# A change to a kernel

A Trainium2 kernel in raw Bass for eight cores. Each change is traced through the code before it is run; then its result is given, and at the end why.

## The inputs

From the reference program:

~~~python
D_MODEL = 1024
BATCH = 8
SEQ = 2048
DEPTH = 1
PLE_DIM = 256
D_FF = 2816
CONV_CH = 512
CONV_K = 3
SSM_WIDTH = 512
SSM_GROUP = 16
SSM_GROUPS = SSM_WIDTH // SSM_GROUP
SSM_STATE = 64
ALPHA = (2.0 * DEPTH) ** 0.25
BETA = (8.0 * DEPTH) ** -0.25
LN_EPS = 1e-5
IN_COLS = 3 * CONV_CH + SSM_WIDTH + 2 * D_MODEL
def setup_inputs(seed: int = 0) -> dict:
    key = jax.random.key(seed)
    ks = jax.random.split(key, 40)
    f32 = jnp.float32
    nrm = lambda k, shape, s: (jax.random.normal(k, shape, f32) * s)
    L = DEPTH
    def gain(k):
        return 1.0 + nrm(k, (L, D_MODEL), 0.01)
    def bias(k, n=D_MODEL):
        return nrm(k, (L, n), 0.01)
    n_idx = jnp.arange(SSM_STATE, dtype=f32)
    lam_re = -0.5 + nrm(ks[20], (L, SSM_GROUPS, SSM_STATE), 0.01)
    lam_im = math.pi * n_idx[None, None, :] + nrm(ks[21], (L, SSM_GROUPS, SSM_STATE), 0.01)
    log_step = jax.random.uniform(ks[22], (L, SSM_GROUPS), f32,
                                  math.log(0.001), math.log(0.1))
    return {
        "x": jax.random.normal(ks[0], (BATCH, SEQ, D_MODEL), f32),
        "p": jax.random.normal(ks[1], (DEPTH, BATCH, SEQ, PLE_DIM), f32),
        "ffn1_w_in": nrm(ks[2], (L, D_MODEL, 2 * D_FF), D_MODEL ** -0.5),
        "ffn1_w_out": nrm(ks[3], (L, D_FF, D_MODEL), BETA * D_FF ** -0.5),
        "ln1_g": gain(ks[4]),
        "ln1_b": bias(ks[5]),
        "mix_w_in": nrm(ks[6], (L, D_MODEL, IN_COLS), D_MODEL ** -0.5),
        "conv_w": nrm(ks[7], (L, CONV_K, CONV_CH), CONV_K ** -0.5),
        "conv_b": bias(ks[8], CONV_CH),
        "conv_w_out": nrm(ks[9], (L, CONV_CH, D_MODEL), BETA * CONV_CH ** -0.5),
        "ssm_lam_re": lam_re,
        "ssm_lam_im": lam_im,
        "ssm_log_step": log_step,
        "ssm_b_re": nrm(ks[23], (L, SSM_GROUPS, SSM_STATE, SSM_GROUP), (2.0 * SSM_GROUP) ** -0.5),
        "ssm_b_im": nrm(ks[24], (L, SSM_GROUPS, SSM_STATE, SSM_GROUP), (2.0 * SSM_GROUP) ** -0.5),
        "ssm_c_re": nrm(ks[25], (L, SSM_GROUPS, SSM_GROUP, SSM_STATE), (2.0 * SSM_STATE) ** -0.5),
        "ssm_c_im": nrm(ks[26], (L, SSM_GROUPS, SSM_GROUP, SSM_STATE), (2.0 * SSM_STATE) ** -0.5),
        "ssm_d": nrm(ks[27], (L, SSM_GROUPS, SSM_GROUP), 1.0),
        "ssm_w_glu": nrm(ks[28], (L, SSM_WIDTH, 2 * D_MODEL), BETA * SSM_WIDTH ** -0.5),
        "mix_w_out": nrm(ks[29], (L, D_MODEL, D_MODEL), BETA * D_MODEL ** -0.5),
        "ln2_g": gain(ks[10]),
        "ln2_b": bias(ks[11]),
        "ffn2_w_in": nrm(ks[12], (L, D_MODEL, 2 * D_FF), D_MODEL ** -0.5),
        "ffn2_w_out": nrm(ks[13], (L, D_FF, D_MODEL), BETA * D_FF ** -0.5),
        "ln3_g": gain(ks[14]),
        "ln3_b": bias(ks[15]),
        "ple_w_in": nrm(ks[16], (L, PLE_DIM, D_MODEL), BETA * PLE_DIM ** -0.5),
        "ple_w_gate": nrm(ks[17], (L, D_MODEL, D_MODEL), D_MODEL ** -0.5),
        "ln4_g": gain(ks[18]),
        "ln4_b": bias(ks[19]),
    }
~~~

## The kernel

This version passes the check below. Parts that the changes do not touch are left out, as marked.

~~~python
import math
from contextlib import ExitStack
import numpy as np
import concourse.bass as bass
import concourse.mybir as mybir
from concourse.bass_utils import run_bass_kernel_spmd
F32 = mybir.dt.float32
BF16 = mybir.dt.bfloat16
U8 = mybir.dt.uint8
AF = mybir.ActivationFunctionType
ALU = mybir.AluOpType
D = 1024
SEQ = 2048
DFF = 2816
NF = DFF // 128
NJ = NF // 2
PLE = 256
# ... lines 18 to 27 stand in the diff
KB = 1024
def chunk_of(k):
    return [i for i, (a, b) in enumerate(WCH) if a <= k < b][0]
def mixer_order():
    def cc(ct):
        return [("cc", ct, th) for th in range(2)]
    def cb(ct):
        return [("cb", ct, th) for th in range(2)]
    def gx(ft):
        return [("gx", ft, th) for th in range(2)]
    def gc(ft):
        return [("gc", ft, th) for th in range(2)]
    def su(a, b):
        return [("su", s) for s in range(a, b)]
    def half(th):
# ... lines 43 to 67 stand in the diff
            if s > 0:
# ... lines 69 to 81 stand in the diff
        embed_at = {3: (0,), 4: (1,), 5: (2, 3), 6: (4,), 7: (5, 6)}
        for s in range(8):
            out.append(("o", m, 1, s))
            if s > 0:
# ... lines 86 to 92 stand in the diff
def banks_of_uses():
    out, last, seen, b = {}, {}, [0] * 8, 0
    for k in psum_order():
        n = 1 if k[0] in ONE_BANK or k[0] == "gc" and k[2] < PRE else 2
        if b + n > 8:
            b = 0
        out[k] = (b, seen[b], [p for p in {last[i]: 0 for i in range(b, b + n) if i in last}])
        seen[b] += 1
        last.update((i, k) for i in range(b, b + n))
        b = (b + n) % 8
    return out
BANKS = banks_of_uses()
def weight_order():
    out = []
    for m in range(2):
# ... lines 108 to 112 left out
        out += [(("cc", m, 0), c), (("su", m), a), (("cb", m), b), (("cc", m, 1), c)]
        out += [(("gc", m, 0), a), (("gc", m, 1), c), (("gc", m, 2), b), (("gc", m, 3), a)]
        out += [(("gs", m, 1), b), (("gs", m, 0), a), (("gs", m, 2), c), (("gs", m, 3), b)]
        out += [(("f", m, 1, j), (a, b, c)[j % 3]) for j in range(NJ)]
        out += [(("pg", m, 0), c), (("pg", m, 1), b)]
# ... lines 118 to 122 left out
def last_use_of_weights(key):
# ... lines 124 to 127 left out
    if key[0] == "su":
        return ("su", key[1], 7)
    if key[0] == "cb":
        return ("cb", key[1], 3, 1)
    if key[0] == "gc":
        return ("gc", key[1], 2 * key[2] + 1, 1)
    if key[0] == "gs":
        return ("ga", key[1], 2 * key[2] + 1, 1)
    return ("pg", key[1], 7)
LN_SEQ = [{"o": (k[1], 2 * k[-2]), "mo": (k[1], 1), "pe": (k[1], 3)}[k[0]] + (k[-1],)
          for k in psum_order() if k[0] in ("o", "mo", "pe")]
LN_N = {k: i for i, k in enumerate(LN_SEQ)}
def tile_no(m, ln, s):
    return LN_N[m, ln, s]
def build_program():
# ... lines 143 to 145 left out
        return nc.dram_tensor(name, list(shape), F32, kind="ExternalInput").ap()
# ... lines 147 to 150 left out
    wo_d = [din("ffn%d_w_out" % i, (128, NF, D)) for i in (1, 2)]
    lng_d = [din("ln%d_g" % i, (1, D)) for i in range(1, 5)]
    lnb_d = [din("ln%d_b" % i, (1, D)) for i in range(1, 5)]
# ... lines 154 to 167 left out
    OFF = {}
# ... lines 169 to 185 left out
    def misc(shape, dtype=F32):
        nonlocal mo
        n = 1
        for s in shape:
            n *= s
        v = view(mo, dtype, shape)
        mo = (mo + n * (4 if dtype == F32 else 2) + 63) // 64 * 64
        return v
# ... lines 194 to 197 left out
    H = view(R1o, BF16, [NF, 1024])
    WOUT = view(R2o, BF16, [NF, 1024])
    WS = [view(OFF["R3"] + 8 * KB * i, BF16, [4096]) for i in range(3)] + [view(R2o + 36 * KB, BF16, [4096])]
    WS8 = [w.rearrange("p (k c) -> p k c", k=8) for w in WS]
    TOEP = view(OFF["S5C"], BF16, [32, 128])
    PT = view(OFF["S5C"] + 8 * KB, BF16, [32, 2, 64])
    QB = view(OFF["S5C"] + 16 * KB, BF16, [16, 2, 128])
    CSP = view(OFF["S5C"], F32, [2, 16, 129])
    IDF = misc([128])
    IDB = misc([128], BF16)
    XBo = mo
    MASK4 = misc([512])
    PWR = misc([2, 16, 8])
    mo = max(mo, XBo + 4 * KB)
    XB = [view(XBo + 2 * KB * i, BF16, [1024]) for i in range(2)]
    CW = misc([4, 4])
    VH = misc([2, 4, 2])
    SC = misc([16, 2])
    RHO = misc([16])
    P128 = misc([2, 16])
    CT = misc([2, 16, 2])
    DSK = misc([32])
    LNS = [misc([6]) for _ in range(2)]
    HALFPI = misc([1])
    ZZ1o = mo
    SM = misc([22, 16])
    PW = misc([2, 16, 9])
    mo = ZZ1o + 4160
    TO = mo
    TMPA = [misc([512]) for _ in range(2)]
    EPS4 = misc([1])
    EPS1 = misc([1])
    EPS16 = misc([1])
    MHALF = misc([1])
    assert mo <= OFF["MISC"] + 16000
    GBs = view(OFF["GB"], F32, [6, 16, 16])
    PN = view(OFF["X"], F32, [16, 2, 128])
    QN = view(OFF["X"] + 16 * KB, F32, [16, 2, 128])
    PNB = view(OFF["X"] + 16 * KB, BF16, [16, 2, 128])
    TMASK = view(OFF["X"] + 24 * KB, F32, [2, 4, 128])
    TA = view(R2o, F32, [16, 128])
    (LR, LI, LS, DT, AA, TH, MAG, ZR, ZI, T1, T2, T3, T4,
     AR, DEN, WR, WI, ER, NI, IR, II) = [SM[:, i, :] for i in range(21)]
    CS = view(R1o, F32, [2, 16, 128])
    SU4 = view(R1o + 16 * KB, BF16, [32, 8, 16])
    UT = view(R1o + 24 * KB, BF16, [32, 128])
    V = view(R1o + 32 * KB, F32, [16, 2, 128])
    TR = [view(R1o + 48 * KB + 4 * KB * i, F32, [4, 2, 128]) for i in range(2)]
    SBF = view(R1o + 56 * KB, BF16, [16, 2, 128])
# ... lines 247 to 256 left out
    HF = view(R1o, F32, [NF, 512])
    WPI, PTT = [H[:, 6:22, 128 * i:128 * i + 128].rearrange("p (k a) c -> p k a c", k=2) for i in range(2)]
    GB4 = [HF[:, 6:22, 64 * i:64 * i + 64] for i in (2, 3)]
    EEp = [view(ZZ1o, F32, [16, 64]), HF[:, 6:22, 256:320]]
# ... lines 261 to 263 left out
    PSALL = es.enter_context(nc.psum_tensor("psall", [128, 4096], F32))
    def bank(key, h=0):
        b = BANKS[key][0] + h
        return PSALL[:, 512 * b:512 * b + 512]
    def pair(key):
        b = BANKS[key][0]
        return PSALL[:, 512 * b:512 * b + 1024]
# ... lines 271 to 304 left out
    s_sbf = sem("sbf_done")
    s_silu = sem("silu_done")
    s_sig = sem("sigmoid_done")
    s_conv = sem("conv_done")
    s_z0 = sem("conv_first_term")
    def full(eng, key):
        eng.wait_ge(s_full, PSN[key] + 1)
    def free(ins, key):
        ins.then_inc(s_free[BANKS[key][0]], 1)
    def wait_freed(eng, key):
        eng.wait_ge(s_free[BANKS[key][0]], BANKS[key][1] + 1)
    x_v = x_d.rearrange("(m c s) d -> m c s d", m=2, s=8)
# ... lines 317 to 323 stand in the diff
        sp.wait_ge(s_pw, 1)
        sp.dma_start(out=cs_d, in_=CSP[:, :, :, 0:128]).then_inc(s_cs[0], 16)
        for m in range(2):
            for ln in range(3):
                if ln == 1:
                    if m == 0:
                        sp.wait_ge(s_cs[0], 16)
                    full(sp, ("o", m, 0, 7))
                    sp.dma_start(out=CS, in_=cs_d).then_inc(s_cs[1], 16)
                if ln == 1:
                    sp.wait_ge(s_tm, 16 * m + 4)
                elif ln == 2:
                    sp.wait_ge(s_y, tile_no(m, 1, 7) + 1)
                elif m == 1:
                    sp.wait_ge(s_y, tile_no(0, 2, 7) + 1)
                else:
                    sp.wait_ge(s_ptdv, 2)
                sp.dma_start(out=GB[:, 0, :], in_=lng_d[ln][0].partition_broadcast(128)).then_inc(s_gb, 16)
                sp.dma_start(out=GB[:, 1, :], in_=lnb_d[ln][0].partition_broadcast(128)).then_inc(s_gb, 16)
                if ln == 0:
                    if m == 0:
                        wait_freed(sp, ("tp", 3))
                    else:
                        full(sp, ("f", 1, 0, 8, 0))
                    for s in range(8):
                        if m == 1:
                            sp.wait_ge(s_out[s], 16)
                        sp.dma_start(out=X[:, s, :], in_=x_v[m, :, s, :]).then_inc(s_x[s], 16)
            for i, src in enumerate((lng_d[3], lnb_d[3])):
                full(sp, ("o", m, 1, 2 + i))
                sp.dma_start(out=GB4[i], in_=src[0].partition_broadcast(128).rearrange("p (a b) -> p a b", a=16)
                             ).then_inc(s_gb4, 16)
            for s in range(8):
                a = 0
                if m == 1 and s == 7:
                    a = 512
                    sp.wait_ge(s_last, 1)
                    sp.dma_start(out=o_v[m, :, s, 0:a], in_=X[:, s, 0:a]).then_inc(s_out[s], 16)
                sp.wait_ge(s_y, tile_no(m, 3, s) + 1)
                sp.dma_start(out=o_v[m, :, s, a:1024], in_=X[:, s, a:1024]).then_inc(s_out[s], 16)
        for s in range(8):
            sp.wait_ge(s_out[s], 32 if s < 7 else 48)
    def pool_program(pool):
        def load_f(m, st, j, halves=(0, 1)):
# ... lines 368 to 374 left out
        def load(key, src):
# ... lines 376 to 378 left out
            n = 3072 if key[0] == "gc" else 4096
            pool.dma_start(out=WS[i][:, 0:n], in_=src).then_inc(s_ws[i], 16)
# ... lines 381 to 383 left out
        def load_xt(m, th, a=0, b=512):
            pool.dma_start(out=XT[:, :, th * 512 + a:th * 512 + b],
                           in_=xt_d[m, th].rearrange("p (k c) -> p k c", k=8)[:, :, a:b]).then_inc(s_xt[th], 16)
        def rstd(m, ln, s):
            n = tile_no(m, ln, s)
# ... lines 389 to 392 left out
        for h, s_half in enumerate((s_xt[0], s_xt_k)):
# ... lines 394 to 405 left out
        for m in range(2):
            for st in range(2):
# ... lines 408 to 422 left out
                if st == 0:
                    load(("cc", m, 0), mcc_d[0])
                    load(("su", m), msu_d)
# ... lines 426 to 429 left out
                    for q in range(4):
                        load(("gc", m, q), mgc_d[q])
                    load(("gs", m, 1), mgs_d[1])
                    load(("gs", m, 0), mgs_d[0])
                    pool.wait_ge(s_sbf, 4 * m + 4)
# ... lines 435 to 441 left out
            for hf in range(2):
                load(("pg", m, hf), pwg_d[hf])
            if m == 0:
                load_f(1, 0, 0)
            for _, ln, s in [k for k in LN_SEQ if k[0] == m and k[1] >= 2]:
                if ln == 2 and s == 0:
                    full(pool, ("o", m, 1, 0))
                    pool.dma_start(out=WPI, in_=pwi_d.rearrange("p (k a c) -> p k a c", k=2, a=8)).then_inc(s_wpi, 16)
                if ln == 2 and s == 1:
                    full(pool, ("o", m, 1, 1))
                    pool.dma_start(out=PTT, in_=pt_d[m].rearrange("p (k a c) -> p k a c", k=2, a=8)).then_inc(s_p, 16)
                if m == 0 and ln == 2 and s == 7:
                    full(pool, ("o", 0, 1, 7))
                    load_f(1, 0, 1)
                if m == 0 and ln == 3 and s == 3:
                    full(pool, ("pg", 0, 3))
                    load_xt(1, 0)
                if m == 0 and ln == 3 and s == 6:
                    full(pool, ("pg", 0, 6))
                    load_xt(1, 1, 0, 384)
                if m == 0 and ln == 3 and s == 7:
                    full(pool, ("pg", 0, 7))
# ... lines 464 to 466 left out
                rstd(m, ln, s)
    def pe_program(pe):
# ... lines 469 to 477 left out
        def transposes(m, ln, s):
            key = ("t", m, ln, s)
            pe.wait_ge(s_xb, 24 * m + 8 * (ln - 1) + s + 1)
            take(key)
            psb = bank(key).bitcast(BF16)
# ... lines 483 to 485 left out
        def ffn_unit(m, st, f, th):
# ... lines 487 to 497 left out
            for h in range(2):
                for k in range(8):
                    if (m, st, f, th, h, k) == (0, 0, 0, 0, 0, 4):
                        pe.wait_ge(s_xt_k, 16)
                    ins = pe.matmul(bank(key, h), lhsT=w[:, k, 128 * h:128 * h + 128], rhs=XT[:, k, th * 512:(th + 1) * 512],
                                    start=k == 0, stop=k == 7)
            ins.then_inc(s_full, 1)
        def ffn_out(m, st, s):
            key = ("o", m, st, s)
            take(key)
            for h in range(2):
                for k in range(NF):
# ... lines 510 to 513 left out
                    ins = pe.matmul(bank(key, h), lhsT=H[:, k, s * 128:(s + 1) * 128],
                                    rhs=WOUT[:, k, h * 512:(h + 1) * 512], start=k == 0, stop=k == NF - 1)
            ins.then_inc(s_full, 1)
        def tables_pt(q):
# ... lines 518 to 522 left out
            for i in range(8):
                gp, ri = 4 * q + i // 2, i % 2
                ins = pe.transpose(pair(("pt", q))[:, i * 128:(i + 1) * 128], PN[:, gp, ri, :], IDF)
            ins.then_inc(s_full, 1)
        def tables_tp(q):
# ... lines 528 to 530 left out
            for par in range(2):
                sl = slice(par * 64, (par + 1) * 64)
                for gpl in range(4):
                    gp = 4 * q + gpl
                    for ri in range(2):
                        ins = pe.matmul(bank(("tp", q), par)[:, gpl * 128:(gpl + 1) * 128], lhsT=PNB[sl, gp, ri, :],
                                        rhs=QB[sl, gp, ri, :], start=ri == 0, stop=ri == 1)
            ins.then_inc(s_full, 1)
        def mixer_use(m, key):
            kind, full_key = key[0], (key[0], m) + key[1:]
            b0 = bank(full_key, 0)
            b1 = bank(full_key, 1) if kind not in ONE_BANK and not (kind == "gc" and key[1] < PRE) else b0
            if kind == "su":
                s = key[1]
                w = WS8[weights(("su", m))]
# ... lines 546 to 550 left out
            elif kind == "cc":
# ... lines 552 to 557 left out
                for h in range(2):
                    c0 = 256 * h + (ct % 2) * 128
                    for k in range(8):
                        ins = pe.matmul(bank(full_key, h), lhsT=w[:, k, c0:c0 + 128],
# ... lines 562 to 569 left out
            elif kind == "ut":
                q = key[1]
                if q == 0:
                    for s in range(4, 8):
                        wait_freed(pe, ("su", m, s))
# ... lines 575 to 579 left out
            elif kind == "e":
# ... lines 581 to 583 left out
                for gpl in range(4):
                    for par in range(2):
                        g = 2 * (4 * q + gpl) + par
                        for ri in range(2):
                            c0 = gpl * 256 + ri * 128
                            ins = pe.matmul(pair(full_key)[par * 64:(par + 1) * 64, c0:c0 + 128],
                                            lhsT=PT[:, g, ri, :], rhs=UT[:, g, :], start=True, stop=True)
            elif kind == "gx":
                ft, th = key[1:]
                w = WS[weights(("gc", m, ft // 2))][:, 1536 * (ft % 2):1536 * (ft % 2) + 1024]
# ... lines 594 to 598 left out
            elif kind == "gc":
                ft, th = key[1:]
                hs = slice(th * 512, (th + 1) * 512)
                w = WS[weights(("gc", m, ft // 2))][:, 1536 * (ft % 2):1536 * (ft % 2) + 1536]
                wgc = w[:, 0:1024].rearrange("p (k c) -> p k c", k=8)
                wco = w[:, 1024:1536].rearrange("p (k c) -> p k c", k=4)
                if ft == 0 and th == 0:
                    for i in range(4):
                        wait_freed(pe, ("cb", m, 2 + i // 2, i % 2))
                take(full_key)
                if ft >= PRE:
                    for k in range(8):
                        pe.matmul(b0, lhsT=wgc[:, k, :], rhs=XT[:, k, hs], start=k == 0, stop=k == 7)
                for k in range(4):
                    ins = pe.matmul(b1, lhsT=wco[:, k, :], rhs=CBZ[:, k, hs], start=k == 0, stop=k == 3)
            elif kind == "y":
# ... lines 615 to 629 stand in the diff
                wait_freed(pe, ("y", m, kt))
                take(full_key)
                psb = b0.bitcast(BF16)
                for t in range(8):
                    ins = pe.transpose(psb[:, t * 128:(t + 1) * 128], STM[:, t, kt * 128:(kt + 1) * 128], IDB)
            elif kind == "gs":
                ft, th = key[1:]
                hs = slice(th * 512, (th + 1) * 512)
                w = WS[weights(("gs", m, ft // 2))][:, 2048 * (ft % 2):2048 * (ft % 2) + 2048]
                wgs = w[:, 0:1024].rearrange("p (k c) -> p k c", k=8)
                wgb = w[:, 1536:2048].rearrange("p (k c) -> p k c", k=4)
                take(full_key)
                for k in range(8):
                    pe.matmul(b0, lhsT=wgs[:, k, :], rhs=XT[:, k, hs], start=k == 0, stop=k == 7)
                if (ft, th) == MERGE[0]:
                    for kt in range(4):
                        wait_freed(pe, ("st", m, kt))
                for k in range(4):
                    ins = pe.matmul(b1, lhsT=wgb[:, k, :], rhs=ST_[:, k, hs], start=k == 0, stop=k == 3)
            else:
                ft, th = key[1:]
                hs = slice(th * 512, (th + 1) * 512)
# ... lines 652 to 657 left out
        def mix_out(m, s):
# ... lines 659 to 664 left out
            for h in range(2):
                for k in range(8):
                    ins = pe.matmul(bank(key, h), lhsT=MG[:, k, s * 128:(s + 1) * 128],
                                    rhs=WMO[:, k, h * 512:(h + 1) * 512], start=k == 0, stop=k == 7)
            ins.then_inc(s_full, 1)
        def gate(m, s):
            key = ("pg", m, s)
            sl = [weights(("pg", m, 0)), weights(("pg", m, 1))]
            wait_freed(pe, ("t", m, 3, s))
            take(key)
            for hf in range(2):
                for k in range(8):
                    ins = pe.matmul(bank(key, hf), lhsT=XT[:, k, s * 128:(s + 1) * 128],
                                    rhs=WS8[sl[hf]][:, k, :], start=k == 0, stop=k == 7)
            ins.then_inc(s_full, 1)
        def embed(m, s):
            key = ("pe", m, s)
            if s == 0:
                pe.wait_ge(s_p, 16 * (m + 1))
                pe.wait_ge(s_wpi, 16 * (m + 1))
            take(key)
            for hf in range(2):
                for kt in range(2):
                    ins = pe.matmul(bank(key, hf).rearrange("p (a c) -> p a c", a=4), lhsT=PTT[:, kt, s, :],
                                    rhs=WPI[:, kt, 4 * hf:4 * hf + 4, :], start=kt == 0, stop=kt == 1)
            ins.then_inc(s_full, 1)
        for key in psum_order():
# ... lines 692 to 704 left out
            elif kind == "pg":
                gate(*key[1:])
            elif kind == "pe":
                embed(*key[1:])
            else:
                mixer_use(key[1], (kind,) + key[2:])
    def act_program(act):
        def evac_t(m, ln, s):
            key = ("t", m, ln, s)
            full(act, key)
            free(act.activation(out=XT[:, :, s * 128:(s + 1) * 128],
                                in_=bank(key).bitcast(BF16).rearrange("p (a b) -> p a b", a=8), func=AF.Copy), key)
        def square(m, l, s, src_key):
            n = tile_no(m, l, s)
            if src_key is None:
                act.wait_ge(s_z4, 8 * m + s + 1)
            else:
                wait_freed(act, src_key)
            if s >= 2 and l in (0, 2):
                full(act, ("t", m, l + 1, s - 2))
            x, unused = X[:, s, :], JUNK if l == 1 else XB[s % 2]
            if l == 3:
                x, unused = x.rearrange("p (a b) -> p a b", a=16), EEp[s % 2]
            act.activation(out=unused, in_=x, func=AF.Square, accum_out=LNS[n % 2][:, 4:5]).then_inc(s_sq, 1)
        def cast(m, l, s):
            n = tile_no(m, l, s)
            act.wait_ge(s_y, n + 1)
            act.activation(out=XB[s % 2], in_=X[:, s, :], func=AF.Copy).then_inc(s_xb, 1)
        def tables_pt(q):
# ... lines 734 to 737 left out
            for i in range(4):
                gp = 4 * q + i
                ins = act.activation(out=PT[:, 2 * gp:2 * gp + 2, :, :],
                                     in_=pair(key)[:, i * 256:(i + 1) * 256].rearrange(
                                         "p (ri par n) -> p par ri n", ri=2, par=2), func=AF.Copy)
            free(ins, key)
        def tables_cast(i):
            if i < 2:
                act.wait_ge(s_ptdv, 2)
                act.activation(out=QB[:, 8 * i:8 * i + 8], in_=QN[:, 8 * i:8 * i + 8], func=AF.Copy).then_inc(s_ptan, 1)
            else:
                act.wait_ge(s_ptan, 4)
                for h in range(2):
# ... lines 751 to 757 stand in the diff
            if m == 0 and st == 0 and u == 2:
                act.wait_ge(s_v, 2)
                act.activation(out=MAG, in_=AA, func=AF.Exp)
                act.activation(out=RHO, in_=AA, func=AF.Exp, scale=8.0)
                act.activation(out=ER, in_=AA, func=AF.Exp, scale=-8.0)
                act.activation(out=ZI, in_=TH, func=AF.Sin, scale=1.0 / 32)
                act.activation(out=ZR, in_=TH, func=AF.Sin, scale=1.0 / 32, bias=HALFPI).then_inc(s_ptan, 1)
# ... lines 765 to 771 stand in the diff
        def mixer_use(m, key):
            kind, full_key = key[0], (key[0], m) + key[1:]
            b0 = bank(full_key, 0)
            b1 = bank(full_key, 1) if kind not in ONE_BANK and not (kind == "gc" and key[1] < PRE) else b0
            if kind == "su":
                full(act, full_key)
                free(act.activation(out=SU4[:, :, key[1], :], in_=b0.rearrange("p (g j) -> p g j", g=32),
                                    func=AF.Copy), full_key)
            elif kind == "cc":
                ct, th = key[1:]
                full(act, full_key)
# ... lines 783 to 801 left out
            elif kind == "ut":
                q = key[1]
                full(act, full_key)
                free(act.activation(out=UT[:, 8 * q:8 * q + 8, :].rearrange("p a b -> p (a b)"),
                                    in_=b0.bitcast(BF16), func=AF.Copy), full_key)
            elif kind == "gx":
# ... lines 808 to 813 left out
            elif kind == "gc" and key[1] >= PRE:
                ft, th = key[1:]
                full(act, full_key)
                wait_freed(act, ("cc", m, 3, th) if ft == PRE else ("gc", m, ft - 1, th))
                act.activation(out=TMPA[th], in_=b0, func=AF.Tanh, scale=0.5).then_inc(s_sig, 1)
            elif kind == "y":
                q = key[1]
                full(act, full_key)
                if q == 0:
                    act.wait_ge(s_sbf, 4 * m + 4)
                for par in range(2):
                    ins = act.activation(
                        out=STM[:, :, 128 * q:128 * q + 128].rearrange("p t (g two i) -> p two g t i", two=2, i=16)[:, par],
                        in_=bank(full_key, par).rearrange("p (g t i) -> p g t i", g=4, t=8),
# ... lines 828 to 834 left out
            elif kind == "gs":
# ... lines 836 to 839 left out
                free(act.activation(out=MT[u % 2], in_=pair(full_key).rearrange("p (a b) -> p a b", a=2),
                                    func=AF.Tanh, scale=0.5), full_key)
        def gate(m, s):
            key = ("pg", m, s)
            full(act, key)
            if s >= 2:
                act.wait_ge(s_z4, 8 * m + s - 1)
                act.wait_ge(s_sq, tile_no(m, 3, s - 2) + 1)
            free(act.activation(out=EEp[s % 2], in_=pair(key).rearrange("p (a b) -> p a b", a=16), func=AF.Sigmoid), key)
        act.wait_ge(s_const, 2)
        for key in psum_order():
# ... lines 851 to 854 left out
                tables_pt(key[1])
            elif kind == "o":
                m, st, s = key[1:]
                square(m, 2 * st, s, key)
                if s == 0:
                    cast(m, 2 * st, 0)
            elif kind == "t":
                m, ln, s = key[1:]
                evac_t(m, ln, s)
                if ln == 2:
                    if s < 4:
# ... lines 866 to 876 stand in the diff
                    square(m, 1, s, key)
# ... lines 878 to 885 stand in the diff
    def dve_program(dve):
        nv = 0
        def chain(ins):
            nonlocal nv
            ins.then_inc(s_v, 1)
            nv += 1
            dve.wait_ge(s_v, nv)
        def tt(o, a, b, op):
            chain(dve.tensor_tensor(o, a, b, op))
        def ts(o, a, s1, s2, op0, op1=None):
            if s2 is None:
                chain(dve.tensor_scalar(o, a, s1, None, op0))
            else:
# ... lines 899 to 905 stand in the diff
            if l == 3:
                x = x.rearrange("p (a b) -> p a b", a=16)
            gain, t = (GB[:, 0, :], T_LN[l][s % 2]) if l < 3 else (GB4[0], x)
            if l == 0:
                dve.wait_ge(s_x[s], 16 * (m + 1))
            if src_key is not None:
                full(dve, src_key)
            ins = dve.scalar_tensor_tensor(out=x, in0=x, scalar=scal, in1=src, op0=ALU.mult,
                                           op1=ALU.add, accum_out=st[:, 0:1])
            if src_key is None:
                ins.then_inc(s_z4, 1)
                dve.wait_ge(s_z4, 8 * m + s + 1)
            else:
                free(ins, src_key)
                wait_freed(dve, src_key)
            ts(st[:, 1:2], st[:, 0:1], -1.0 / 1024, None, ALU.mult)
            chain(dve.scalar_tensor_tensor(out=st[:, 2:3], in0=st[:, 1:2], scalar=st[:, 1:2], in1=eps, op0=ALU.mult,
                                           op1=ALU.subtract))
            def variance():
# ... lines 925 to 938 stand in the diff
            dve.wait_ge(s_rstd, n + 1)
            x = X[:, s, :]
            if l == 3:
                x = x.rearrange("p (a b) -> p a b", a=16)
            bias, t = (GB[:, 1, :], T_LN[l][s % 2]) if l < 3 else (GB4[1], x)
            if (m, l, s) == (1, 3, 7):
                dve.scalar_tensor_tensor(out=x[:, 0:8], in0=t[:, 0:8], scalar=LNS[n % 2][:, 5:6], in1=bias[:, 0:8],
                                         op0=ALU.mult, op1=ALU.add).then_inc(s_last, 1)
                x, t, bias = x[:, 8:16], t[:, 8:16], bias[:, 8:16]
            dve.scalar_tensor_tensor(out=x, in0=t, scalar=LNS[n % 2][:, 5:6], in1=bias,
                                     op0=ALU.mult, op1=ALU.add).then_inc(s_y, 1)
        def prologue():
# ... lines 951 to 953 left out
            yield
            dve.wait_ge(s_ptan, 2)
            def square(n):
                for _ in range(n):
                    tt(T1, ZR, ZR, ALU.mult)
                    tt(T2, ZI, ZI, ALU.mult)
                    tt(T3, ZR, ZI, ALU.mult)
                    tt(ZR, T1, T2, ALU.subtract)
                    ts(ZI, T3, 2.0, None, ALU.mult)
# ... lines 963 to 982 left out
            for _ in range(2):
                square(2)
                yield
            square(1)
# ... lines 987 to 989 left out
            yield
# ... lines 991 to 993 left out
            yield
            doubling(PW, 2, TA[:, :, 0:2])
            yield
            doubling(PW, 4, TA[:, :, 0:4])
            yield
            for k in range(8):
                cp(PWR[:, :, :, 7 - k], PW[:, :, :, k])
            yield
            square(2)
            yield
            square(1)
            unit_length()
            yield
# ... lines 1007 to 1011 left out
            yield
            for n in (2, 4, 8, 16):
                doubling(CSP, n, TA[:, :, 0:n])
                yield
            doubling(CSP, 32, TA[:, :, 0:32])
            yield
            doubling(CSP, 64, TA[:, :, 0:64])
            dve.tensor_copy(P128, CSP[:, :, :, 128]).then_inc(s_pw, 1)
            yield
# ... lines 1021 to 1028 left out
            yield
# ... lines 1030 to 1041 left out
            yield
            cmul(BBr, BBi, Bre, Bim, wide(WR), wide(WI), TAs, TAs)
            yield
            def v4(ap):
                return ap.rearrange("p g (s j) -> p g s j", s=8)
            def pw_b(pw, ri):
                return pw[:, ri, :, :].unsqueeze(3).broadcast_to([128, 16, 8, 16])
# ... lines 1049 to 1052 left out
            TA4 = v4(TA)
            PWQ = PW[:, :, :, 1:9]
            tt(PNr, pw_b(PWR, 0), bc_b(BBr), ALU.mult)
            yield
            tt(TA4, pw_b(PWR, 1), bc_b(BBi), ALU.mult)
            yield
            tt(PNr, PNr, TA4, ALU.subtract)
            yield
            tt(PNi, pw_b(PWR, 0), bc_b(BBi), ALU.mult)
            yield
            tt(TA4, pw_b(PWR, 1), bc_b(BBr), ALU.mult)
# ... lines 1064 to 1069 stand in the diff
            yield
            tt(TA4, pw_b(PWQ, 1), bc_b(BBi), ALU.mult)
            yield
            tt(QNr, QNr, TA4, ALU.subtract)
            yield
            tt(QNi, pw_b(PWQ, 1), bc_b(BBr), ALU.mult)
            yield
            tt(TA4, pw_b(PWQ, 0), bc_b(BBi), ALU.mult)
            yield
            dve.scalar_tensor_tensor(out=QNi, in0=QNi, scalar=-1.0, in1=TA4, op0=ALU.mult,
                                     op1=ALU.subtract).then_inc(s_ptdv, 1)
        def tables_tp(q):
            key = ("tp", q)
            full(dve, key)
            msk = MASK4.rearrange("p (a b) -> p a b", a=4).unsqueeze(1).broadcast_to([128, 2, 4, 128])
            tt(TMASK, pair(key).rearrange("p (a b c) -> p a b c", a=2, b=4), msk, ALU.mult)
            for gpl in range(4):
                for par in range(2):
                    g = 2 * (4 * q + gpl) + par
                    ins = dve.scalar_tensor_tensor(out=TOEP[:, g, :], in0=IDF, scalar=DSK[:, g:g + 1],
                                                   in1=TMASK[:, par, gpl, :], op0=ALU.mult, op1=ALU.add)
            free(ins, key)
# ... lines 1092 to 1098 stand in the diff
            free(dve.tensor_tensor(H[:, f, th * 512:(th + 1) * 512], TMPA[u % 2], bank(key, 1), ALU.mult), key)
            if m == 0 and st == 0:
                next(steps, None)
                if u == PT_AFTER[0]:
                    assert next(steps, "end") == "end"
        def rotate_in(m, q):
            key = ("e", m, q)
            g4 = slice(4 * q, 4 * q + 4)
            cr = CS[:, 0, g4, :].unsqueeze(2).broadcast_to([128, 4, 2, 128])
            ci = CS[:, 1, g4, :].unsqueeze(2).broadcast_to([128, 4, 2, 128])
            e = pair(key).rearrange("p (g r b) -> p g r b", g=4, r=2)
# ... lines 1110 to 1117 left out
            for gp in range(4 * q, 4 * q + 4):
                for ri in range(2):
                    ins = dve.tensor_tensor_scan(V[:, gp, ri, :], V[:, gp, ri, :], RHO[:, gp:gp + 1].broadcast_to([128, 128]),
                                                 SC[:, gp, ri:ri + 1], ALU.add, ALU.mult)
            chain(ins)
        def rotate_out(m, q):
            g4 = slice(4 * q, 4 * q + 4)
# ... lines 1125 to 1130 left out
            cp(SBF[:, g4, :, 0], SC[:, g4, :])
            tt(SBF[:, g4, 0, 1:128], t0[:, :, 0, :], t1[:, :, 1, :], ALU.subtract)
            dve.tensor_tensor(SBF[:, g4, 1, 1:128], t0[:, :, 1, :], t1[:, :, 0, :], ALU.add).then_inc(s_sbf, 1)
            dve.wait_ge(s_sbf, 4 * m + q + 1)
# ... lines 1135 to 1148 left out
        def mixer_use(m, key):
            kind, full_key = key[0], (key[0], m) + key[1:]
            b0 = bank(full_key, 0)
            b1 = bank(full_key, 1) if kind not in ONE_BANK and not (kind == "gc" and key[1] < PRE) else b0
# ... lines 1153 to 1169 left out
            elif kind == "gc":
# ... lines 1171 to 1173 left out
                if ft < PRE:
                    wait_freed(dve, ("gx", m, ft, th))
# ... lines 1176 to 1187 left out
                    full(dve, ("y", m, 3))
                free(dve.tensor_copy(ST_[:, key[1], :], b0.bitcast(BF16)), full_key)
            elif kind == "ga":
                ft, th = key[1:]
                t2, t3 = MT[MERGE_N[ft, th] % 2][:, 0, :], MT[MERGE_N[ft, th] % 2][:, 1, :]
                wait_freed(dve, ("gs", m, ft, th))
                full(dve, full_key)
                free(dve.scalar_tensor_tensor(out=t3, in0=t3, scalar=1.0, in1=b0, op0=ALU.add, op1=ALU.mult), full_key)
                wait_freed(dve, full_key)
                chain(dve.scalar_tensor_tensor(out=t2, in0=t2, scalar=1.0, in1=t3, op0=ALU.add, op1=ALU.mult))
                m1 = M1[ft][:, th * 512:(th + 1) * 512]
# ... lines 1199 to 1211 stand in the diff
        dve.memset(HALFPI, math.pi / 2)
        dve.memset(EPS4, 4 * EPS)
        dve.memset(EPS1, EPS)
        dve.memset(EPS16, 16 * EPS)
        dve.memset(MHALF, -0.5)
        dve.memset(VH, 0.0)
        dve.memset(SC, 0.0).then_inc(s_const, 1)
        dve.wait_ge(s_idf, 2)
        dve.tensor_copy(IDB, IDF).then_inc(s_const, 1)
        for key in psum_order():
            kind = key[0]
            if kind == "f":
                ffn_unit(*key[1:])
            elif kind == "tp":
                tables_tp(key[1])
            elif kind == "o":
                m, st, s = key[1:]
                ln_sum(m, 2 * st, s, pair(key), key, 2 * ALPHA, EPS4)
                if behind is not None:
                    ln_out(*behind)
                behind = None
                ln_out(m, 2 * st, s)
# ... lines 1234 to 1244 stand in the diff
                    behind = None
            elif kind not in ("pt", "t", "pg"):
                mixer_use(key[1], (kind,) + key[2:])
    sp_program(nc.sync)
    pool_program(nc.gpsimd)
    pe_program(nc.tensor)
    act_program(nc.scalar)
    dve_program(nc.vector)
    es.close()
    return nc
_NC_CACHE = {}
def kernel(**inputs):
# ... lines 1257 to 1261 left out
    def rows(a):
# ... lines 1263 to 1269 left out
    for i in (1, 2):
        wi = rows(f["ffn%d_w_in" % i]).reshape(128, 8, 2, NJ, 2, 128)
        shared["ffn%d_w_in" % i] = flat(wi.transpose(3, 0, 4, 1, 2, 5), 2)
        shared["ffn%d_w_out" % i] = np.ascontiguousarray(rows(f["ffn%d_w_out" % i]))
    for i in range(1, 5):
        shared["ln%d_g" % i] = f["ln%d_g" % i].reshape(1, -1)
        shared["ln%d_b" % i] = f["ln%d_b" % i].reshape(1, -1)
    mwi, glu, cwo = rows(f["mix_w_in"]), rows(f["ssm_w_glu"]), rows(f["conv_w_out"])
# ... lines 1278 to 1285 left out
    shared["mix_w_out"] = np.ascontiguousarray(rows(f["mix_w_out"]))
    shared["ple_w_gate"] = flat(rows(f["ple_w_gate"]).reshape(128, 8, 2, 512).transpose(2, 0, 1, 3), 2)
    shared["ple_w_in"] = flat(rows(f["ple_w_in"]), 1)
# ... lines 1289 to 1296 left out
    for c in range(NCORES):
# ... lines 1298 to 1303 left out
        in_maps.append(d)
    res = run_bass_kernel_spmd(nc, in_maps, core_ids=list(range(NCORES)))
    return np.stack([np.asarray(r["out"], dtype=np.float32) for r in res.results], axis=0)
~~~

## The check

Each version is built for the chip and then run in the instruction-level simulator with its race detector on. The run must end, and the outputs must be finite and agree with the reference within bounds. A version can fail by a data race, a semaphore race, a deadlock, NaN or inf, wrong values, a read of memory that it has not written, or a refusal by the build. The simulator fills memory that was never written with NaN and refuses most reads of bytes that still belong to an earlier tile.

## Change 1, to the kernel above

~~~diff
--- before.py
+++ after.py
@@ -18,10 +18,11 @@
 ALPHA = 2.0 ** 0.25
 EPS = 1e-5
 NCORES = 8
-PT_AFTER = (31, 32, 33, 34)
+PT_AFTER = (32, 33, 34, 35)
 CAST_AFTER = (33, 34, 35)
-TP_AFTER = (36, 38, 40, 42)
+TP_AFTER = (37, 39, 41, 42)
 PRE = 4
+CAST_BEHIND = {0: 3, 1: 4, 2: 5, 4: 6, 5: 7}
 MERGE = [(ft, th) for ft in (2, 3, 0, 1, 4, 5, 6, 7) for th in range(2)]
 MERGE_N = {u: i for i, u in enumerate(MERGE)}
 WCH = [(0, 6), (6, 12), (12, 17), (17, 22)]
@@ -43,25 +44,27 @@
         return [("cc", 0, th), ("cc", 1, th)]
     out = half(0) + su(0, 4) + half(1) + su(4, 7) + cb(0) + su(7, 8) + [("ut", q) for q in range(4)]
     out += [("e", 0)] + cc(2) + cb(1) + gx(0) + [("e", 1)] + cc(3) + cb(2) + gx(1) + [("e", 2)] + cb(3) + [("e", 3)]
-    out += gx(2) + gx(3) + gc(0) + gc(1) + gc(4) + gc(5) + gc(6) + gc(7) + [("y", 0), ("y", 1)] + gc(2)
-    out += [("y", 2), ("y", 3)]
-    out += gc(3) + [("st", kt) for kt in range(4)]
+    out += gx(2) + gx(3) + gc(0) + gc(1) + gc(4) + gc(5) + gc(6) + gc(7) + [("y", q) for q in range(4)]
+    out += gc(2) + gc(3) + [("st", kt) for kt in range(4)]
     for ft, th in MERGE:
         out += [("gs", ft, th), ("ga", ft, th)]
     return out
 CCN = {k[1:]: i for i, k in enumerate([k for k in mixer_order() if k[0] == "cc"])}
-UNITS = [(f, th) for th in range(2) for f in range(4)] + [(f, th) for f in range(4, NF) for th in range(2)]
-UN = {u: i for i, u in enumerate(UNITS)}
+def units(m, st):
+    n = 4 if (m, st) == (0, 0) else 5
+    return [(f, th) for th in range(2) for f in range(n)] + [(f, th) for f in range(n, NF) for th in range(2)]
+UNITS = {(m, st): units(m, st) for m in range(2) for st in range(2)}
+UN = {(m, st) + u: i for m, st in UNITS for i, u in enumerate(UNITS[m, st])}
 def psum_order():
     out = []
     def unit(m, st, i):
-        out.append(("f", m, st) + UNITS[i])
+        out.append(("f", m, st) + UNITS[m, st][i])
         if m == 0 and st == 0 and i in PT_AFTER:
             out.append(("pt", PT_AFTER.index(i)))
         if m == 0 and st == 0 and i in TP_AFTER:
             out.append(("tp", TP_AFTER.index(i)))
     for m in range(2):
-        for i in range(len(UNITS)):
+        for i in range(2 * NF):
             unit(m, 0, i)
         for s in range(8):
             out.append(("o", m, 0, s))
@@ -69,13 +72,13 @@
                 out.append(("t", m, 1, s - 1))
         for k in mixer_order():
             out.append((k[0], m) + k[1:])
-            if k == ("su", 3):
+            if k == ("su", 1):
                 out.append(("t", m, 1, 7))
         for s in range(8):
             out.append(("mo", m, s))
             if 3 <= s < 7:
                 out.append(("t", m, 2, s - 3))
-        for i in range(len(UNITS)):
+        for i in range(2 * NF):
             unit(m, 1, i)
             if i < 4:
                 out.append(("t", m, 2, 4 + i))
@@ -86,7 +89,7 @@
                 out.append(("t", m, 3, s - 1))
             for e in embed_at.get(s, ()):
                 out += [("pg", m, e), ("pe", m, e)]
-        out += [("t", m, 3, 7), ("pg", m, 7), ("pe", m, 7)]
+        out[-1:] = [("t", m, 3, 7), ("pe", m, 6), ("pg", m, 7), ("pe", m, 7)]
     return out
 PSN = {k: i for i, k in enumerate(psum_order())}
 ONE_BANK = ("su", "cb", "ut", "st", "gx", "ga", "t")
@@ -317,7 +320,7 @@
     o_v = out_d.rearrange("(m c s) d -> m c s d", m=2, s=8)
     def sp_program(sp):
         sp.dma_start(out=SM[:, 0:3, :].rearrange("p a b -> p (a b)"), in_=lam_d).then_inc(s_par, 16)
-        full(sp, ("f", 0, 0) + UNITS[3])
+        full(sp, ("f", 0, 0) + UNITS[0, 0][3])
         sp.dma_start(out=GBs[:, 0:4, :, :].rearrange("p a b c -> p (a b c)"), in_=bc_d).then_inc(s_bc, 16)
         sp.dma_start(out=DSK, in_=dsk_d).then_inc(s_bc, 16)
         sp.dma_start(out=CW.rearrange("p a b -> p (a b)"), in_=cw_d).then_inc(s_bc, 16)
@@ -615,15 +618,17 @@
                 q = key[1]
                 pe.wait_ge(s_sbf, 4 * m + q + 1)
                 take(full_key)
-                for par in range(2):
-                    sl = slice(par * 64, (par + 1) * 64)
-                    for gpl in range(4):
-                        gp = 4 * q + gpl
-                        g = 2 * gp + par
-                        o = bank(full_key, par)[:, gpl * 128:(gpl + 1) * 128]
-                        pe.matmul(o, lhsT=UT[:, g, :], rhs=TOEP[:, g, :], start=True, stop=False)
-                        for ri in range(2):
-                            ins = pe.matmul(o, lhsT=SBF[sl, gp, ri, :], rhs=QB[sl, gp, ri, :],
+                rows = [slice(0, 64), slice(64, 128)]
+                for gpl in range(4):
+                    gp = 4 * q + gpl
+                    o = [bank(full_key, par)[:, gpl * 128:(gpl + 1) * 128] for par in range(2)]
+                    for i in range(2):
+                        for par in range(2):
+                            g, sl = 2 * gp + par, rows[i ^ par]
+                            pe.matmul(o[par], lhsT=UT[sl, g, :], rhs=TOEP[sl, g, :], start=i == 0, stop=False)
+                    for ri in range(2):
+                        for par in range(2):
+                            ins = pe.matmul(o[par], lhsT=SBF[rows[par], gp, ri, :], rhs=QB[rows[par], gp, ri, :],
                                             start=False, stop=ri == 1)
             elif kind == "st":
                 kt = key[1]
@@ -751,7 +756,7 @@
                     ins = act.activation(out=PNB[:, 8 * h:8 * h + 8], in_=PN[:, 8 * h:8 * h + 8], func=AF.Copy)
                 ins.then_inc(s_ptan, 1)
         def ffn_unit(m, st, f, th):
-            u = UN[f, th]
+            u = UN[m, st, f, th]
             if m == 0 and st == 0 and u == 1:
                 act.wait_ge(s_par, 16)
                 act.activation(out=DT, in_=LS, func=AF.Exp).then_inc(s_ptan, 1)
@@ -765,7 +770,7 @@
             key = ("f", m, st, f, th)
             full(act, key)
             if u >= 2:
-                wait_freed(act, ("f", m, st) + UNITS[u - 2])
+                wait_freed(act, ("f", m, st) + UNITS[m, st][u - 2])
             act.activation(out=TMPA[u % 2], in_=bank(key, 0), func=AF.Silu).then_inc(s_silu, 1)
             if m == 0 and st == 0 and u in CAST_AFTER:
                 tables_cast(CAST_AFTER.index(u))
@@ -866,11 +871,10 @@
                         square(m, 1, s + 3, ("mo", m, s + 3))
                     if s < 6:
                         cast(m, 1, s + 2)
-                elif s < 7:
+                elif s < (2 if ln == 3 else 7):
                     cast(m, ln - 1, s + 1)
-                elif ln == 3:
-                    square(m, 3, 5, None)
-                    square(m, 3, 6, None)
+                elif ln == 3 and s == 7:
+                    gate(m, 6)
             elif kind == "mo":
                 m, s = key[1:]
                 if s < 3 or s == 7:
@@ -878,8 +882,12 @@
                 if s in (1, 2):
                     cast(m, 1, s - 1)
             elif kind == "pg":
-                gate(*key[1:])
-            elif kind == "pe" and key[2] not in (5, 6):
+                m, s = key[1:]
+                if s != 6:
+                    gate(m, s)
+                if s in CAST_BEHIND:
+                    cast(m, 2, CAST_BEHIND[s])
+            elif kind == "pe":
                 square(key[1], 3, key[2], None)
             elif kind != "tp":
                 mixer_use(key[1], (kind,) + key[2:])
@@ -899,7 +907,7 @@
                 chain(dve.tensor_scalar(o, a, s1, s2, op0, op1))
         def cp(o, a):
             chain(dve.tensor_copy(o, a))
-        def ln_sum(m, l, s, src, src_key, scal, eps):
+        def ln_sum(m, l, s, src, src_key, scal, eps, before=None):
             n = tile_no(m, l, s)
             st = LNS[n % 2]
             x = X[:, s, :]
@@ -925,14 +933,16 @@
                 dve.wait_ge(s_sq, n + 1)
                 dve.scalar_tensor_tensor(out=st[:, 3:4], in0=st[:, 4:5], scalar=1.0 / 1024, in1=st[:, 2:3],
                                          op0=ALU.mult, op1=ALU.subtract).then_inc(s_var, 1)
-            if l == 3:
+            if before is not None:
+                ln_out(*before)
+            if l in (1, 3):
                 variance()
             if s == 0 and l < 3:
                 dve.wait_ge(s_gb, 32 * (3 * m + l + 1))
             elif s == 0:
                 dve.wait_ge(s_gb4, 32 * (m + 1))
             chain(dve.scalar_tensor_tensor(out=t, in0=x, scalar=st[:, 1:2], in1=gain, op0=ALU.add, op1=ALU.mult))
-            if l < 3:
+            if l in (0, 2):
                 variance()
         def ln_out(m, l, s):
             n = tile_no(m, l, s)
@@ -1064,6 +1074,7 @@
             yield
             dve.tensor_tensor(PNi, PNi, TA4, ALU.add).then_inc(s_ptdv, 1)
             dve.wait_ge(s_ptdv, 1)
+            yield
             cmul(BBr, BBi, Cre, Cim, wide(IR), wide(II), TAs, TAs)
             yield
             tt(QNr, pw_b(PWQ, 0), bc_b(BBr), ALU.mult)
@@ -1092,7 +1103,7 @@
             wait_freed(dve, key)
         steps = prologue()
         def ffn_unit(m, st, f, th):
-            u = UN[f, th]
+            u = UN[m, st, f, th]
             key = ("f", m, st, f, th)
             full(dve, key)
             dve.wait_ge(s_silu, (2 * m + st) * 44 + 8 * (m + st) + u + 1)
@@ -1199,13 +1210,13 @@
                 wait_freed(dve, ("gc", m, ft, th))
                 dve.scalar_tensor_tensor(out=MG[:, ft, th * 512:(th + 1) * 512], in0=m1, scalar=2.0, in1=t2,
                                          op0=ALU.mult, op1=ALU.add).then_inc(s_tm, 1)
-        def embed(m, s):
+        def embed(m, s, before):
             key = ("pe", m, s)
             full(dve, key)
             wait_freed(dve, ("pg", m, s))
             free(dve.tensor_tensor(EEp[s % 2], pair(key).rearrange("p (a b) -> p a b", a=16), EEp[s % 2], ALU.mult), key)
             wait_freed(dve, key)
-            ln_sum(m, 3, s, EEp[s % 2], None, ALPHA, EPS1)
+            ln_sum(m, 3, s, EEp[s % 2], None, ALPHA, EPS1, before)
         behind = None
         dve.memset(IDF, 1.0)
         dve.memset(MASK4, 1.0)
@@ -1234,11 +1245,9 @@
             elif kind in ("mo", "pe"):
                 m, s = key[1:]
                 if kind == "mo":
-                    ln_sum(m, 1, s, pair(key), key, 4 * ALPHA, EPS16)
+                    ln_sum(m, 1, s, pair(key), key, 4 * ALPHA, EPS16, behind)
                 else:
-                    embed(m, s)
-                if behind is not None:
-                    ln_out(*behind)
+                    embed(m, s, behind)
                 behind = (m, 1 if kind == "mo" else 3, s)
                 if s == 7:
                     ln_out(*behind)
~~~

### Trace

1. The diff, hunk by hunk.
 - Constants: `PT_AFTER`, `TP_AFTER` move by up to one unit; `CAST_BEHIND` is new.
 - Mixer order: all four `y` precede `gc(2)`, `gc(3)`.
 - `UNITS`, `UN` become dicts by `(m, st)`, five leading f except at (0,0).
 - `psum_order`: `t(m,1,7)` follows `su 1`; the tail becomes `pg6, t7, pe6, pg7, pe7`. `BANKS`, `PSN` are recomputed.
 - SP: new `UNITS` index.
 - PE `y`: the K=128 TOEP product splits into two K=64 row halves, interleaved over two banks.
 - ACT: new indices; casts of ln 2 move behind `pg`; `gate(6)` moves to `t7`; squares 5 and 6 go to their own `pe`.
 - DVE: `ln_sum` gains `before`; variance for l=1 moves ahead of the gain; one extra `yield`.

2. Prologue. Does the assert at `u == PT_AFTER[0]` still hold? The old version makes 32 calls of `next(steps, None)` (u=0..31) and one that must return "end". The new one has one more yield and one more call (u=0..32), so the generator is exhausted at the same place. ACT's `tables_cast(0)` at u=33 waits `s_ptdv` 2, whose last increment is in DVE's turn at u=32 or earlier; that turn needs only silu 32, already issued. `s_ptan`: 1 at u=1, 2 at u=2, 4 after casts at 33 and 34, so `act.wait_ge(s_ptan, 4)` at 35 is met, and QN is read before PNB overwrites it. `pt(0)` at 32 still precedes the casts. tp at 37 to 42 lies below 44. The waits inside PE's and ACT's `tables_pt` and before the WOUT load over TA are left out.

3. Units. With n=5, indices 0..4 are f 0..4 th 0, 5..9 the same with th 1, 10 is (5,0), the last (21,1) is 43: 44 units, each once. In st 1, are the th=1 columns transposed in time? `t(m,2,4+i)` follow units 0..3; th=1 starts at unit 5. Weights: j=0,1,2 are live together, and `(a, b, c)[j % 3]` gives three slots where that line is printed. j=3 reuses the slot of j=0, whose last matmul (1,1) is unit 6; j=3 is first read at unit 12. Pool's exact order for (1,0), and the weight lines for it, are left out. `s_silu` counts with u, the position in each list, so `(2 * m + st) * 44 + 8 * (m + st) + u + 1` still matches. `TMPA[u % 2]` is guarded through `UNITS[m, st][u - 2]`. SP's `("f", 1, 0, 8, 0)` still exists.

4. `t(m,1,7)` after `su 1`. PE waits `s_xb` 24m+8, from `cast(m,0,7)`, which ACT performs at `t(m,1,6)`, ahead of the mixer; that needs DVE's `ln_out(m,0,7)` at `o 7`, also ahead. ACT evacuates in the same key order. No new cycle, and columns 896..1023 arrive earlier for the th=1 uses.

5. `y`. For one gpl the issue order is A(par0, rows 0-63), B(par1, rows 64-127), C(par0, rows 64-127), D(par1, rows 0-63), then SBF E(par0, low), F(par1, high), G(par0, low), H(par1, high). Coverage: `rows[i ^ par]` gives par0 low then high, par1 high then low, so each group sums all 128 rows. lhsT and rhs share `sl`, so row positions agree.
 Does a `start` wipe a live group? The Trainium skill's PSUM page says it clears bits over the whole bank. A starts bank 0 and B bank 1; both groups close at G and H before the next gpl starts. Each bank has one open group. Earlier columns keep their data, as only bits are cleared.

6. The same page warns that different row tiles must not write one bank at once. Bank 0 is written by A (low), C (high), E (low), G (low). C shares rows with B, and B lies after A; E shares rows with D, and D lies after C. Bank 1: B (high), D (low), F (high), H (high). D follows A and C in order, with C queued behind B on the same rows; F follows E, which shares rows with D. So two row tiles next to each other in the stream always target different banks, and a same-bank change of row tile has a same-row predecessor between. The TensorE page states that MATMULs start and end in program order, so the one increment on H also covers G.

7. Moving `y(2)`, `y(3)` ahead of `gc(2)`. They need `s_sbf` 4m+3 and 4m+4. ACT at `y(0)` already waits `s_sbf, 4 * m + 4`. DVE's `rotate_out` calls stand in left-out lines, so their place is not printed. The M1 writes of `gc(2)` now come later than `y(2)` and `y(3)`, which read UT, TOEP, SBF and QB, not M1. Weight slot c (gc 1) is held to `gc(3,1)` as before. `full(dve, ("y", m, 3))` comes later, at `st`.

8. ACT tail. The order is o3, t2, pg0, pe0, o4, t3, pg1, pe1, o5, t4, pg2, pe2, pg3, pe3, o6, t5, pg4, pe4, o7, t6, pg5, pe5, pg6, t7, pe6, pg7, pe7; `out[-1:]` is indeed `pe 6`. Casts: 0 at o0, 1 at t0, 2 at t1, then 3,4,5,6,7 at pg0, pg1, pg2, pg4, pg5: each tile once, in order, so `s_xb` keeps its meaning. PE needs cast 3 at t3, after pg0; cast 5 at t5, after pg2; cast 7 at t7, after pg5. None is needed before it is issued.
 Does a cast overwrite XB too early? Cast 3 writes XB[1]; its reader t1 was passed by `full(act, key)` at t1 and again by square(2,3). Cast 7: square(2,7) waited `full` of t5. Square(2,4) writes XB[0] after `full` of t2. All closed.

9. Could ACT and DVE block each other at a cast? Cast 4 at pg1 waits `s_y` of (2,4): DVE at o4 runs `ln_sum`, then `ln_out` of pe0, needing the variance of pe0, whose square ACT ran at pe0. Cast 7 needs o7 and pe4, both earlier on ACT. No cycle.

10. `gate(6)` at t7. PE runs pg6, then t7. Could t7 need pg6's bank? pg6 takes b, b+1 and t7 the next bank, or 0 if b was 6, so `take` does not ask for pg6. ACT evacuates t7, then frees pg6. pe6 on DVE waits `wait_freed(dve, ("pg", m, s))`, and ACT squares 6 only afterwards. EEp[0]: gate 6 waits `s_z4` 8m+5 (embed 4) and square 4. Pool's `full(pool, ("pg", 0, 6))` covers columns 512..895 only; t7 writes 896 on.

11. `ln_sum` with `before`. For mo1: the sum releases the bank, `ln_out(mo0)` runs, then the variance waits for `s_sq` of mo1. ACT at mo1 runs square(1) and then cast(1,0), which waits `s_y` of mo0, issued before that variance. At mo3 ACT's square sits at `t(2,0)`, whose cast 0 was at mo1; then cast(1,2) needs `ln_out(mo2)`, inside `ln_sum(mo3)`. At mo6 the square is at `t(2,3)`, likewise. For pe7, `before` is pe6, whose square precedes `pg7`. The `ln_out` order stays that of LN_SEQ, so `s_y` counts hold.
 LNS[n % 2]: Pool's column 5 for n is triggered by variance n, which follows `ln_out(n-1)` and `ln_out(n-2)`. The gain reads column 1 while Pool writes column 5: disjoint. `t` is chained before its own `ln_out`.

12. Weighing. No fault is met in the printed lines. The riskiest new access is the alternation of row halves into two banks in `y`; `g, sl = 2 * gp + par, rows[i ^ par]` closes it by putting a same-row matmul between any two row tiles of one bank. Left open are unprinted lines: the weight order for (1,0), the `rotate_out` placement and the table waits. The forecast is a pass.

Verdict before the run: it passes the check (chance of passing: 80 in 100).

### Result

The version failed with a data race.

~~~text
PsumBankConflict: PSUM bank conflict (core 0): PE WRITE(psall) and the earlier PE WRITE(psall) both use PSUM bank 2, partitions 0-31, and nothing orders them: the earlier instruction is PE instruction #1745 and engine PE is only synchronized with PE instructions through #1708. PSUM collision: two Tensor Engine matmuls from different row tiles (stationary operands at SBUF partitions 0 and 64, tiling mode 64x128) write the same PSUM bank quadrant (partitions 0-127 and 0-127) without ordering. The PE array runs different row tiles of one tiling mode concurrently; on trn2 this is NRT error 1004 (PSUM_COLLISION) at 4 or more fp32 columns per matmul and silently wrong sums at 1-2 columns.
Prior Instruction I-2588 :  PE Matmult out=[dt.float32@psall_set+1024:[[4096, 128], [1, 128]]] in=[dt.bfloat16@arena_set+86016:[[106304, 64], [1, 128]], dt.bfloat16@arena_set+40960:[[106304, 64], [1, 128]]] start_tensor_calc=True stop_tensor_calc=False tile_size=(64, 128) tile_position=(0, 0) 
Current Instruction I-2590 :  PE Matmult out=[dt.float32@psall_set+1024:[[4096, 128], [1, 128]]] in=[dt.bfloat16@arena_set+6889472:[[106304, 64], [1, 128]], dt.bfloat16@arena_set+6844416:[[106304, 64], [1, 128]]] start_tensor_calc=False stop_tensor_calc=False tile_size=(64, 128) tile_position=(64, 0) 
~~~

## Trying a fix

The message sets I-2590 against I-2588. Both write `psall` at fp32 offset 1024, so bank 2, columns 0-127, with tile positions (64, 0) and (0, 0) in mode 64x128. They are the two halves of one TOEP product in `y`: for par 0, `rows[i ^ par]` gives rows 0-63 and then 64-127, with only the par 1 matmul of rows 64-127, into the other bank, between. Step 6 took that matmul as a separator. It shares rows with the later matmul only, and neither it nor queue order makes the later one wait for the earlier write to complete. Par 1 makes the same slip in reverse. A repair must keep each bank to one row tile. Summing TOEP at K=128 does so without a semaphore wait, while the SBF products stay interleaved.

~~~diff
--- before.py
+++ after.py
@@ -623,8 +623,7 @@
                     gp = 4 * q + gpl
                     o = [bank(full_key, par)[:, gpl * 128:(gpl + 1) * 128] for par in range(2)]
-                    for i in range(2):
-                        for par in range(2):
-                            g, sl = 2 * gp + par, rows[i ^ par]
-                            pe.matmul(o[par], lhsT=UT[sl, g, :], rhs=TOEP[sl, g, :], start=i == 0, stop=False)
+                    for par in range(2):
+                        g = 2 * gp + par
+                        pe.matmul(o[par], lhsT=UT[:, g, :], rhs=TOEP[:, g, :], start=True, stop=False)
                     for ri in range(2):
                         for par in range(2):
~~~

Among the 64-row matmuls, bank par now receives only `rows[par]`, and the full-height TOEP matmul beside them is the pairing that the passing kernel already had. Each bank has one open group, closed before the next gpl starts, and the increment still sits on the last matmul. The new order of TOEP and SBF matmuls adds little risk. The larger one is a second fault in the reordered mixer or the normalisation tail, which this report may have hidden. Chance of passing: 82 in 100.

The patched version passed the check.

The run confirms that the patched version passes, though it was not run on a chip. The patch cures the fault and keeps the SBF interleave; it gives up the row split of the TOEP product. "A repair must keep each bank to one row tile" is too strong: a completion wait between the two tiles' writes would also do. The printed code shows no other such place, and the other hunks were run only together.

## Why change 1 failed

The deciding rule is on the Trainium skill's PSUM page and in the message: different row tiles may not access one bank at the same time, and software must synchronize them. Before the change, `lhsT=UT[:, g, :]` spanned all 128 rows, and `sl` tied the SBF products of each bank to one row tile. A chip may be harmed: the page measured error 1004 at four or more columns, and these have 128.

The trace in hindsight. Step 6 went wrong. It named the rule and the pair A and C, then closed it with "C shares rows with B, and B lies after A". That proves at most that C follows B; B uses the other rows from A, so nothing makes B wait for A. "E shares rows with D" fails likewise as protection for C and E. For bank 1 the step leaned on issue order, "D follows A and C in order", although matmuls with ordered starts and ends can still overlap: the TensorE page gives starts about 4 ns apart for different row groups. "F follows E, which shares rows with D" fails too: F uses the other rows from E, so nothing makes F wait for D. Its other use of program order, that the one increment on H also covers G, is sound. The issue list in step 5, A low, B high, C high, against the PSUM page's row-tile warning, showed the fault before the run. Step 12 then rested the pass on that argument.

A smaller slip did not decide the run. In step 11, "which follows `ln_out(n-1)` and `ln_out(n-2)`" does not hold for every n: at `o 4`, `ln_sum` runs its variance before `ln_out` of pe0, which is n-1. The slot `LNS[n % 2]` is shared only with n-2, whose `ln_out` has been issued by then.

To carry over. When a matmul is split into row halves, list per PSUM bank and quadrant the row tile of each write: two different row tiles of one tiling mode need a real completion order between them, and a matmul on other rows or another bank in between gives none.
